# A change to a kernel

A Trainium2 kernel in raw Bass. Each change is traced through the code before it is run; then its result is given, and at the end why.

## The inputs

From the reference program:

~~~python
D_MODEL = 1024
BATCH = 1
SEQ = 512
DEPTH = 2
N_MIXERS = 2
N_META = 16
N_S5_LAYERS = (DEPTH + N_MIXERS - 1) // N_MIXERS
N_ATTN_LAYERS = DEPTH // N_MIXERS
S5_GROUP = 16
S5_GROUPS = D_MODEL // S5_GROUP
S5_STATE = 64
DT_MIN = 1e-3
DT_MAX = 1e-1
DA_HEADS = 8
DA_HEAD_DIM = D_MODEL // DA_HEADS // 2
DA_V_DIM = 2 * DA_HEAD_DIM
ROPE_THETA = 10000.0
Q_BLOCK = 128
D_FF = 256 * ((int(8 * D_MODEL / 3) + 255) // 256)
CONV_WIDTH = 3
EPS = 1e-6
kernel_name = "hybrid_s5_diffattn_convffn"
~~~

The reference program's inputs, by name, type and shape:

~~~text
x: float32 [1, 512, 1024]
meta_tokens: float32 [16, 1024]
norm_mix_gain: float32 [2, 1024]
norm_ffn_gain: float32 [2, 1024]
s5_a_re: float32 [1, 64, 64]
s5_a_im: float32 [1, 64, 64]
s5_log_dt: float32 [1, 64]
s5_b_re: float32 [1, 64, 64, 16]
s5_b_im: float32 [1, 64, 64, 16]
s5_c_re: float32 [1, 64, 16, 64]
s5_c_im: float32 [1, 64, 16, 64]
s5_d: float32 [1, 1024]
s5_w_glu: float32 [1, 1024, 2048]
s5_b_glu: float32 [1, 2048]
attn_w_qkv: float32 [1, 1024, 3072]
attn_lambda: float32 [1, 4, 64]
attn_subln_gain: float32 [1, 128]
attn_w_o: float32 [1, 1024, 1024]
ffn_w_up: float32 [2, 1024, 5632]
ffn_conv_w: float32 [2, 3, 5632]
ffn_conv_b: float32 [2, 5632]
ffn_w_down: float32 [2, 2816, 1024]
final_norm_gain: float32 [1024]
~~~

## The kernel

This version passes the check below. Parts that the changes do not touch are left out, as marked.

~~~python
import math
from contextlib import ExitStack
import numpy as np
import concourse.bass as bass
from concourse import mybir
F32 = mybir.dt.float32
F32R = mybir.dt.float32r
ACT = mybir.ActivationFunctionType
ALU = mybir.AluOpType
AX = mybir.AxisListType
P = 128
D = 1024
CT = D // P
META = 16
SEQ = 512
L = META + SEQ
# ... lines 17 to 19 left out
G, NST, GC = 64, 64, 16
T = 8
NK = L // T
BG = P // GC
HEADS, HD = 8, 64
LAMBDA_INIT = 0.8 - 0.6 * math.exp(-0.3 * 1)
CONV_W, CONV_B, GAIN_MIX, GAIN_FFN, B_GLU, SUBLN = 0, 264, 352, 368, 384, 400
PV_COLS = 401
U_GLU, U_UP0, U_DN0, U_QKV, U_WO, U_UP1, U_DN1, U_END = 0, 16, 60, 84, 108, 116, 160, 184
ALL = ((0, 264), (264, 264))
FROM12 = ((12, 258), (270, 258))
FROM16 = ((16, 256), (272, 256))
# ... lines 32 to 38 stand in the diff
TWO_PI = 2.0 * math.pi
PI_A = 6.28125
PI_B = float(np.float32(round((TWO_PI - PI_A) * 2 ** 21) / 2 ** 21))
PI_C = float(np.float32(TWO_PI - PI_A - PI_B))
PI_MAX = 3.1415925
FREE = 1
def shape_constants():
    eye = np.eye(P, dtype=np.float32)
    swap64 = np.roll(eye, 64, axis=0)
    swap32 = np.zeros((P, P), np.float32)
    for p in range(P):
# ... lines 50 to 62 stand in the diff
    def __call__(self, ins):
        ins.then_inc(self.sem, 1)
        self.k += 1
        self.eng.wait_ge(self.sem, self.base + self.k)
    def enter(self, i, steps):
        self.start, self.steps = self.base + self.k, steps
        self.base, self.k = i * steps + self.start, 0
    def leave(self, rounds):
        assert self.k == self.steps, (self.k, self.steps)
        self.base, self.k = self.start + rounds * self.steps, 0
def build(nc, inp, out):
    ds = bass.ds
    consts = nc.inline_tensor(shape_constants(), name="shape_constants").ap()
    ctx = ExitStack()
    with ctx:
        def sem(name):
            return ctx.enter_context(nc.semaphore(name))
        top = [0]
        def at(name, shape, dt, offset=None):
# ... lines 82 to 90 left out
        O_ACTH = top[0]
# ... lines 92 to 95 left out
        wH = at("wH", [P, 4, 8, P], F32R)
        O_WL = top[0]
        wL = at("wL", [P, 4, 8, P], F32R)
        O_WH = O_WL - 4096
        cst = at("cst", [P, 514], F32)
        PV = at("PV", [P, PV_COLS], F32)
        O_SCR = top[0]
        ones = at("ones", [P, P], F32)
        rstd = at("rstd", [P, L], F32)
# ... lines 105 to 110 left out
        tiny = at("tiny", [P, 640], F32)
# ... lines 112 to 114 left out
        qk = at("qk", [P, 4, L], F32, offset=O_ACTH)
        qk0 = at("qk0", [P, 2 * HEADS, META], F32, offset=O_ACTH + 4 * L)
        O_VTOK = O_ACTH + 4 * L + 2 * HEADS * META
        vtok = at("vtok", [P, NT, D], F32, offset=O_VTOK)
        O_OT = O_VTOK + NT * D
        oH = at("oH", [P, CT, L], F32R, offset=O_OT)
        oL = at("oL", [P, CT, L], F32R, offset=O_OT + CT * L)
        o_att = [O_OT + 2 * CT * L]
        def att(name, shape, dt=F32):
            t = at(name, shape, dt, offset=o_att[0])
            words = int(np.prod(shape[1:])) * mybir.dt.size(dt) // 4
            o_att[0] += -(-words // 8) * 8
            assert o_att[0] <= O_ACTL + FT * L
            return t
# ... lines 129 to 143 stand in the diff
        ytok = at("ytok", [P, SEQ // P, D], F32, offset=O_HG)
        ysq = at("ysq", [P, P], F32, offset=O_HG + 4 * D)
        END = (229344 - WORDS0) // 4
        assert top[0] <= END, (top[0], END)
        ident, swap64, swap32, mask = (cst[:, i * P:(i + 1) * P] for i in range(4))
        sgn, nsgn = cst[:, 512:513], cst[:, 513:514]
        ps = ctx.enter_context(nc.psum_tensor("ps", [P, 8, 512], F32))
        def pspan(slot, spans):
            return ps[:, 2 * slot:2 * slot + 2, 0:spans[0][1]]
        def span(ap, spans):
            t0, w = spans[0]
            return ap[:, t0:t0 + 2 * w].rearrange("p (a b) -> p a b", a=2)
        ps_row = ps[:, :, :].rearrange("p b t -> p (b t)")
        def score_base(i):
# ... lines 158 to 179 stand in the diff
        w_used = sem("w_used")
        glu_w = inp["s5_w_glu"]
        qkv_w, wo_w = inp["attn_w_qkv"], inp["attn_w_o"]
        up_w, down_w = inp["ffn_w_up"], inp["ffn_w_down"]
        def cols(mat, c0, r0=0, nk=8):
            return mat[r0:r0 + nk * P, ds(c0, P)].rearrange("(k p) c -> p k c", p=P)
        def load_unit(sp, n, src, slot, nk=8):
            if not isinstance(n, int) or n >= 2:
                sp.wait_ge(w_lo, n - 1)
            sp.dma_start(raw[:, slot % 2, 0:nk, :], src).then_inc(raw_in[slot % 2], 16)
        def split_hi(act, n, slot, half, nk=8):
            act.wait_ge(raw_in[slot % 2], half * 16 + 16)
            if not isinstance(n, int) or n >= 4:
                act.wait_ge(w_used, n - 3)
            nc.scalar.activation(wH[:, slot, 0:nk], raw[:, slot % 2, 0:nk], ACT.Copy).then_inc(w_hi, 1)
        def split_lo(pool, n, slot, nk=8):
            pool.wait_ge(w_hi, n + 1)
            nc.gpsimd.tensor_tensor(wL[:, slot, 0:nk], raw[:, slot % 2, 0:nk], wH[:, slot, 0:nk].bitcast(F32),
                                    ALU.subtract).then_inc(w_lo, 1)
        def unit_products(pe, n, slot, bank, xH, xL, spans, kt0, nk, first, last, ready=None):
            pe.wait_ge(w_hi, n + 1)
            pe.wait_ge(w_lo, n + 1)
            for k in range(nk):
                kt = kt0 + k
                if ready is not None:
                    ready(kt)
                for w, x, s0, s1 in ((wH, xH, True, False), (wH, xL, False, False), (wL, xH, False, True)):
                    for b, (t0, tw) in enumerate(spans):
                        mm = nc.tensor.matmul(ps[:, bank + b, 0:tw], w[:, slot, k, :], x[:, kt, t0:t0 + tw],
                                              start=first and k == 0 and s0,
                                              stop=last and k == nk - 1 and s1)
            mm.then_inc(w_used, 1)
        O = [O_HG]
        def s5(name, shape, dt=F32):
# ... lines 214 to 272 left out
        eps_col = tiny[:, 0:1]
        nlam = tiny[:, 1:2]
        lam_s = tiny[:, 2:4]
# ... lines 276 to 286 stand in the diff
        lam = tiny[:, 128:384]
        s_const = sem("s_const")
        s_x2 = sem("s_x2")
# ... lines 290 to 328 left out
        h_new = [sem(f"h_new{i}") for i in range(4)]
# ... lines 330 to 360 left out
        rope_ps = sem("rope_ps")
        qk_set = sem("qk_set")
        v_norm = sem("v_norm")
        v_turned = sem("v_turned")
        v_set = sem("v_set")
# ... lines 366 to 372 stand in the diff
        probs_set = sem("probs_set")
        diff_set = sem("diff_set")
        pt_ps = sem("pt_ps")
        at_set = sem("at_set")
        o_ps = sem("o_ps")
        o_set = sem("o_set")
        o_sq = sem("o_sq")
        sub_root = sem("sub_root")
        on_set = sem("on_set")
        ot_ps = sem("ot_ps")
        o_hi = sem("o_hi")
        o_lo = sem("o_lo")
# ... lines 385 to 398 left out
        def normed_x(V, b, par):
            V.tensor_tensor(xn[:, :], xb[:, par].rearrange("k j (g c) -> k g j c", c=GC),
                            ssq[:, 0].unsqueeze(1).unsqueeze(3).broadcast_to([NK, BG, T, GC]), ALU.mult).then_inc(xn_set, 1)
        def input_powers(V, link, F, b, t):
            over = lambda x: x[:, ds(b * BG, BG)].unsqueeze(2).broadcast_to([P, BG, T, GC])
# ... lines 404 to 408 left out
            V.tensor_tensor(F[:, :], F[:, :], t, ALU.add).then_inc(f_set, 1)
        block = ctx.enter_context(nc.Block())
        def ffn_loads(sp, l):
# ... lines 412 to 415 left out
            with sp.Fori(0, 2) as i:
                for c in range(12):
                    kc, nk = c % 3, (8, 8, 6)[c % 3]
# ... lines 419 to 421 left out
        def _(sp):
            sp.dma_start(cst[:, :], consts[:, 0:514]).then_inc(s_const, 16)
            sp.wait_ge(s_an, 96)
            sp.wait_ge(s_bn, 32)
            sp.wait_ge(s_cn, 32)
            sp.wait_ge(s_dt, 16)
            sp.dma_start(X2[0:2], inp["meta_tokens"].rearrange("(k j) d -> k j d", j=T)).then_inc(s_x2, 16)
            sp.dma_start(X2[2:NK], inp["x"][0].rearrange("(k j) d -> k j d", j=T)).then_inc(s_x2, 16)
# ... lines 430 to 436 left out
            def toeplitz(b, par):
                sp.wait_ge(kp_set, b + 1)
# ... lines 439 to 444 left out
            def load_next(b, par):
                sp.wait_ge(xt_ps, b - 1)
                sp.wait_ge(xn_set, b - 1)
# ... lines 448 to 457 left out
            for n in range(2, 16):
                load_unit(sp, n, cols(glu_w[0], (n % 2) * D + (n // 2) * P), n)
            ffn_loads(sp, 0)
# ... lines 461 to 466 stand in the diff
            ffn_loads(sp, 1)
            for t in range(SEQ // P):
                sp.wait_ge(y_out, t + 1)
                sp.dma_start(out[0][t * P:(t + 1) * P, :], ytok[:, t]).then_inc(out_done, 16)
            sp.wait_ge(out_done, 16 * (SEQ // P))
        @block.tensor
        def _(pe):
# ... lines 474 to 602 left out
            def hg_ready(i):
                def ready(kt):
                    pe.wait_ge(hg_hi[i], kt + 1)
                    pe.wait_ge(hg_lo[i], kt + 1)
# ... lines 607 to 616 left out
            def ffn(l, spans, spans_down):
# ... lines 618 to 636 left out
                with pe.Fori(0, 2) as i:
                    for m in range(4):
                        pe.wait_ge(h_new[1 + 2 * l], (i * 4 + (m - 1) if m else i * 3) + FREE)
                        for kc in range(3):
                            def ready(kt):
                                pe.wait_ge(act_hi[l], kt + 1)
                                pe.wait_ge(act_lo[l], kt + 1)
                            nk = (8, 8, 6)[kc]
# ... lines 645 to 650 left out
            def y_transposes(ct, n, m):
                pe.wait_ge(h_new[3], n + FREE)
# ... lines 653 to 659 left out
            def unit_part(n, k0, k1):
                if k0 == 0:
                    pe.wait_ge(w_hi, U_QKV + n + 1)
                    pe.wait_ge(w_lo, U_QKV + n + 1)
                    if n < 2:
                        pe.wait_ge(h_new[1], CT - 1 + n + FREE)
                    elif n > 2:
                        old = n - 3 if n < 5 else n - 2
                        if old % 3 < 2:
                            pe.wait_ge(rope_ps, 2 * (old // 3) + old % 3 + 1)
                        else:
                            pe.wait_ge(v_set, old // 3 + 1 + FREE)
                for k in range(k0, k1):
# ... lines 673 to 675 left out
                    for w, x, s0, s1 in ((wH, hgH, True, False), (wH, hgL, False, False), (wL, hgH, False, True)):
                        for b, (t0, tw) in enumerate(ALL):
                            mm = nc.tensor.matmul(ps[:, unit_bank(n) + b, 0:tw], w[:, n % 4, k, :], x[:, k, t0:t0 + tw],
                                                  start=k == 0 and s0, stop=k == 7 and s1)
                if k1 == 8:
                    mm.then_inc(w_used, 1)
            def v_transposes(h):
                pe.wait_ge(v_norm, h + 1 + FREE)
                bank = unit_bank(3 * h + 2)
# ... lines 685 to 711 stand in the diff
                    mm = masked(1)
                else:
                    piece(0, 0, 400, True)
                    piece(1, 384, nk, False)
                    piece(0, 400, nk, False)
# ... lines 717 to 721 left out
            def turn_head(h):
                pe.wait_ge(on_set, h + 1)
                pe.wait_ge(o_lo, h + FREE)
                if h >= HEADS - 2:
# ... lines 726 to 760 stand in the diff
                    pe.wait_ge(o_set, n)
# ... lines 762 to 768 stand in the diff
                if n + 2 < NS:
# ... lines 770 to 777 stand in the diff
                    unit_part(v_next, 0, 3)
                elif i == 2 and more:
# ... lines 780 to 795 stand in the diff
                elif i == 1 and more:
                    unit_part(v_next, 3, 5)
                elif i == 2 and more:
                    unit_part(v_next, 7, 8)
                    if more_q:
                        unit_part(q_next, 0, 1)
                elif i == 3 and more:
# ... lines 803 to 812 stand in the diff
                unit_part(1, 0, 8)
                unit_part(2, 0, 8)
                unit_part(3, 0, 4)
                v_transposes(0)
                pe.wait_ge(mask_set, 1)
                scores(0)
                unit_part(3, 4, 6)
# ... lines 820 to 839 stand in the diff
            qkv_attention()
            out_projection()
            ffn(1, FROM12, FROM16)
        @block.scalar
        def _(act):
            for s in (v_set, y_sqs):
# ... lines 846 to 849 left out
            act.dma_start(gd[:, 0:T], inp["norm_mix_gain"][0].rearrange("(g c) -> g c", c=GC).unsqueeze(1)
                          .broadcast_to([G, T, GC])).then_inc(s_an, 16)
            act.dma_start(gd[:, T], inp["s5_d"][0].rearrange("(g c) -> g c", c=GC)).then_inc(s_an, 16)
            act.dma_start(sm[:, 0], inp["s5_log_dt"].broadcast_to([P, G])).then_inc(s_dt, 16)
            act.dma_start(Bn[:, 0], inp["s5_b_re"][0].rearrange("g n c -> g (n c)")).then_inc(s_bn, 16)
            act.dma_start(Bn[:, 1], inp["s5_b_im"][0].rearrange("g n c -> g (n c)")).then_inc(s_bn, 16)
            for c, name in enumerate(("s5_c_re", "s5_c_im")):
                act.dma_start(Cn[:, :, c], inp[name][0].rearrange("(t g) c n -> (g c) t n", t=CT)).then_inc(s_cn, 16)
            act.dma_start(lam, inp["attn_lambda"][0].rearrange("a b -> (a b)").unsqueeze(0)
                          .broadcast_to([P, 4 * HD])).then_inc(lam_in, 16)
            cw = inp["ffn_conv_w"].rearrange("l j (t p) -> (l j t) p", p=P)
            rows = lambda a: a.rearrange("l (t p) -> (l t) p", p=P)
            for t, r0, src in ((0, 0, cw[0:P]), (1, 0, cw[P:2 * P]), (2, 0, cw[2 * P:264]),
# ... lines 863 to 865 left out
                act.dma_start(vstage[r0:r0 + src.shape[0], t], src).then_inc(s_vec, 16)
            act.wait_ge(ones_set, 1)
            act.wait_ge(s_dt, 16)
            nc.scalar.activation(sm[:, 1], sm[:, 0], ACT.Exp).then_inc(pro_act_dt, 1)
# ... lines 870 to 900 left out
            for j in range(T):
                nc.scalar.activation(junk[0:NK], X2[:, j], ACT.Square,
                                     accum_out=ssq[:, 0, j:j + 1]).then_inc(act_seq, 1)
# ... lines 904 to 968 left out
            def round_hg(i, ct, gain, new):
                act.wait_ge(h_new[new[0]], new[1] + FREE)
                nc.scalar.activation(hgH[:, ds(ct, 1)], hT[:, ds(ct, 1)], ACT.Copy,
                                     scale=PV[:, ds(gain, 1)]).then_inc(hg_hi[i], 1)
            def glu():
# ... lines 974 to 976 left out
                with act.Fori(0, 4) as i:
                    for q in range(2):
# ... lines 979 to 983 left out
                        nc.scalar.activation(span(cg, ALL), gate, ACT.Sigmoid,
                                             bias=PV[:, ds(i * 2 + (B_GLU + 8 + q), 1)]).then_inc(glu_sig, 1)
                        round_hg(0, i * 2 + q, i * 2 + (GAIN_FFN + q), (0, i * 2 + (q + 1)))
            def root(i):
                act.wait_ge(stat_ps[i], 1)
                nc.scalar.activation(span(sqt, ALL), ps[:, STAT[i]:STAT[i] + 2, 0:264], ACT.Sqrt, bias=eps_col,
                                     scale=1.0 / D).then_inc(stat_sqrt[i], 1)
            def ffn(l, spans, t0):
# ... lines 992 to 1009 left out
                else:
                    act.wait_ge(w_used, nd)
# ... lines 1012 to 1017 left out
                    act.wait_ge(y_set, CT + 1 + FREE)
                    nc.scalar.activation(yrt, ytot, ACT.Sqrt, bias=eps_col, scale=1.0 / D).then_inc(y_root, 1)
            def out_squares(n):
                act.wait_ge(y_set, n + 1 + FREE)
                for t in range(SEQ // P):
                    if n + t:
                        act.wait_ge(y_sqs, 4 * n + t + FREE)
                    ins = nc.scalar.activation(ysq[:, :], ps[:, n % 2, t * P:(t + 1) * P], ACT.Square,
                                               accum_out=ysum[:, 4 * n + t:4 * n + t + 1])
                    ins.then_inc(y_sqs, 1)
            def rope_swap(n):
                r = 2 * (n // 3) + n % 3
                act.wait_ge(w_used, U_QKV + n + 1)
                if r >= 2:
                    act.wait_ge(qk_set, r + FREE)
                turned_half = rope_at[r % 2][1]
                for q in range(4):
                    p = 32 * (q ^ 1)
                    ins = nc.scalar.activation(span(turned_half[32 * q:32 * q + 32], ALL),
                                               ps[p:p + 32, unit_bank(n):unit_bank(n) + 2, 0:264], ACT.Copy,
                                               scale=1.0 if n % 3 else -SCALE)
                ins.then_inc(rope_sw, 1)
            def split_next(n):
                split_hi(act, U_QKV + n + 4, n % 4, (U_QKV + n + 4) // 2)
            def v_out(h):
                act.wait_ge(v_turned, h + 1 + FREE)
                b = unit_bank(3 * h + 2)
                o = slice(h * P, (h + 1) * P)
# ... lines 1046 to 1098 stand in the diff
                nc.scalar.activation(identB[:, :], ident, ACT.Copy)
                nc.scalar.activation(maskB[:, :], mask, ACT.Copy).then_inc(mask_set, 1)
                rope_swap(0)
                split_next(0)
                rope_swap(1)
                split_next(1)
                split_next(2)
                v_out(0)
# ... lines 1107 to 1113 stand in the diff
                head_out(HEADS - 1)
            def out_projection():
                with act.Fori(0, 2) as i:
                    for m in range(4):
                        split_hi(act, i * 4 + (U_WO + 4 + m), m, i * 2 + (U_WO // 2 + 2 + m // 2))
# ... lines 1119 to 1122 left out
            nc.scalar.activation(lam_e, lam_s, ACT.Exp).then_inc(lam_exp, 1)
# ... lines 1124 to 1127 left out
        def _(dve):
# ... lines 1129 to 1243 left out
            def kernel_diagonal(b):
                dve.wait_ge(k_copied, b + 1)
                k0 = Kp[:, :, 7 * GC:8 * GC]
# ... lines 1247 to 1330 left out
            def ffn(l, spans, spans_down, t0):
# ... lines 1332 to 1372 left out
                else:
                    with dve.Fori(0, 2) as i:
                        link.enter(i, 0)
                        for m in range(4):
                            n = i * 4 + m
                            dve.wait_ge(w_used, i * 12 + (nd + 3 * m + 3))
# ... lines 1379 to 1383 left out
                            V.tensor_tensor((cg, cv)[m % 2][:, 0:SEQ].rearrange("p (a b) -> p a b", a=2), h,
                                            pspan(2 + m % 2, spans_down), ALU.add).then_inc(h_new[3], 1)
# ... lines 1386 to 1389 left out
                    dve.wait_ge(y_sqs, 4 * CT + FREE)
                    V.tensor_reduce(ytot, ysum.rearrange("p (n t) -> p t n", t=4), AX.X, ALU.add).then_inc(y_set, 1)
                    dve.wait_ge(y_root, 1)
                    link(V.reciprocal(yinv, yrt))
                    dve.wait_ge(y_set, CT + 1 + FREE)
# ... lines 1395 to 1403 left out
            def rope(n):
                h, j = n // 3, n % 3
                dve.wait_ge(rope_sw, 2 * h + j + 1)
                V.scalar_tensor_tensor(span(rope_at[j][0], ALL), pspan(unit_bank(n) // 2, ALL), 1.0 if j else -SCALE,
                                       span(cs[:, 0], ALL), ALU.mult, ALU.mult).then_inc(rope_ps, 1)
# ... lines 1409 to 1422 stand in the diff
                link(V.reciprocal(inv[:, i], esum))
                link(V.tensor_scalar(ratio, esum[:, 0:1], inv[:, i, 1:2], nlam, ALU.mult, ALU.mult))
# ... lines 1425 to 1511 stand in the diff
                link(V.reciprocal(rstd[:, :], sqt[:, :]))
                V.tensor_tensor(cs[:, :], cs[:, :], rstd[:, :].unsqueeze(1).broadcast_to([P, 2, L]),
                                ALU.mult).then_inc(qk_set, 1)
                dve.wait_ge(qk_set, 1 + FREE)
                dve.wait_ge(lam_exp, 1)
                link(V.tensor_tensor(nlam, lam_e[:, 1:2], lam_e[:, 0:1], ALU.subtract))
                link(V.tensor_scalar(nlam, nlam, LAMBDA_INIT, None, ALU.subtract))
                link(V.tensor_scalar(sub_gain, PV[:, SUBLN:SUBLN + 1], 1.0 - LAMBDA_INIT, None, ALU.mult))
                rope(0)
                rope(1)
                norm_v(0)
                maxima(0)
# ... lines 1524 to 1530 stand in the diff
                with dve.Fori(0, 2) as i:
                    for m in range(4):
                        n = i * 4 + m
# ... lines 1534 to 1540 stand in the diff
                h = span(hT[:, ds(ct, 1)].rearrange("p a t -> p (a t)"), spans)
                V.tensor_tensor(h, h, pspan(2 + m % 2, spans), ALU.add).then_inc(h_new[1 + 2 * l], 1)
            glu()
            ffn(0, ALL, ALL, 0)
# ... lines 1545 to 1548 left out
            V.tensor_reduce(lam_s, t, AX.X, ALU.add).then_inc(lam_sum, 1)
# ... lines 1550 to 1553 left out
        def _(pool):
# ... lines 1555 to 1654 left out
            def rope(n):
                h, j = n // 3, n % 3
                straight, turned_half = rope_at[j]
                pool.wait_ge(rope_ps, 2 * h + j + 1)
                link(V.tensor_tensor(turned_half, turned_half, cs[:, 1], ALU.mult))
                V.tensor_tensor(qk[:, 2 * j + h % 2], straight, turned_half, ALU.add)
                V.tensor_tensor(qk0[:, j * HEADS + h], straight[:, 0:META], turned_half[:, 0:META],
                                ALU.add).then_inc(qk_set, 1)
# ... lines 1663 to 1668 stand in the diff
                        rope(n)
                    split_lo(pool, U_QKV + 4 + n, n % 4)
                    if n and n % 3 == 0:
# ... lines 1672 to 1698 left out
~~~

## The check

Each version is built for the chip and then run in the instruction-level simulator with its race detector on. The run must end, and the outputs must be finite and agree with the reference within bounds. A version can fail by a data race, a semaphore race, a deadlock, NaN or inf, wrong values, a read of memory that it has not written, or a refusal by the build. The simulator fills memory that was never written with NaN and refuses most reads of bytes that still belong to an earlier tile.

## Change 1, to the kernel above

~~~diff
--- before.py
+++ after.py
@@ -32,7 +32,18 @@
 TILES = ((0, META),) + tuple((META + P * i, P) for i in range(SEQ // P))
 NT = len(TILES)
 NQ = NT - 1
-NS = HEADS * NQ
+NS = HEADS * NQ + 1
+FIRST_STEP = (HEADS - 1) * NQ
+def step_of(h, i):
+    return h * NQ + i + (h == HEADS - 1)
+def place_of(s):
+    if s == FIRST_STEP:
+        return HEADS - 1, NQ
+    return (s // NQ, s % NQ) if s < FIRST_STEP else (HEADS - 1, s - 1 - FIRST_STEP)
+def n_keys(i):
+    return P if i == NQ else sum(TILES[i + 1])
+def n_tiles(i):
+    return 1 if i == NQ else i + 2
 SCALE = HD ** -0.5
 WORDS0 = 16512
 MAGIC = 1.5 * 2.0 ** 23
@@ -50,13 +61,14 @@
         swap32[p ^ 32, p] = 1.0
     q, k = np.arange(P)[:, None], np.arange(P)[None, :]
     mask = np.where(k <= q, 0.0, 2.0 ** 100).astype(np.float32)
+    first_mask = np.where((k <= q) & (k // META == q // META), 0.0, 2.0 ** 100).astype(np.float32)
     sign = np.where(np.arange(P) < 64, 1.0, -1.0).astype(np.float32)[:, None]
     half = HD // 2
     inv = (10000.0 ** (-np.arange(half, dtype=np.float32) / np.float32(half))).astype(np.float32)
     ang = (np.arange(L, dtype=np.float32)[None, :] * inv[:, None]).astype(np.float32)
     cos = np.tile(np.cos(ang), (4, 1)).astype(np.float32)
     sin = np.tile(np.concatenate([-np.sin(ang), np.sin(ang)]), (2, 1)).astype(np.float32)
-    return np.concatenate([eye, swap64, swap32, mask, sign, -sign, cos, sin], axis=1)
+    return np.concatenate([eye, swap64, swap32, mask, sign, -sign, cos, sin, first_mask], axis=1)
 class Chain:
     def __init__(self, eng, sem):
         self.eng, self.sem, self.base, self.k = eng, sem, 0, 0
@@ -129,15 +141,12 @@
         Pb = att("Pb", [P, 2, L])
         Ab = att("Ab", [P, L])
         AT = att("AT", [P, NT, P])
-        Ob = att("Ob", [P, 2, NQ, P])
-        On = att("On", [P, NQ, P])
-        S0 = att("S0", [META, 2, HEADS, META])
-        P0 = att("P0", [META, 2, HEADS, META])
-        A0 = att("A0", [META, HEADS, META])
-        AT0 = att("AT0", [META, HEADS, META])
-        O0 = att("O0", [META, HEADS, P])
-        ON0 = att("ON0", [META, HEADS, P])
-        f0 = att("f0", [META, 128])
+        Ob = att("Ob", [P, 2, NQ + 1, P])
+        On = att("On", [P, NQ + 1, P])
+        v0T = att("v0T", [P, HEADS, META])
+        V0 = att("V0", [P, P])
+        mask0 = att("mask0", [P, P])
+        mask0B = att("mask0B", [P, P], mybir.dt.bfloat16)
         identB = att("identB", [P, P], mybir.dt.bfloat16)
         maskB = att("maskB", [P, P], mybir.dt.bfloat16)
         osq = att("osq", [P, P])
@@ -158,22 +167,24 @@
             return (112, 640) if i == NQ - 1 else (0, 512)
         def score_row(i, c):
             b = score_base(i)[c]
-            return ps_row[:, b:b + sum(TILES[i + 1])]
+            return ps_row[:, b:b + n_keys(i)]
         def score_rows(i):
             b0, b1 = score_base(i)
-            return ps_row[:, b0:2 * b1 - b0].rearrange("p (c k) -> p c k", c=2)[:, :, 0:sum(TILES[i + 1])]
+            return ps_row[:, b0:2 * b1 - b0].rearrange("p (c k) -> p c k", c=2)[:, :, 0:n_keys(i)]
         def probs_at(i):
             b = 2 * 512 + 384 if i == NQ - 1 else 3 * 512
-            return ps_row[:, b:b + (i + 2) * P]
+            return ps_row[:, b:b + n_tiles(i) * P]
         def out_at(i):
-            return ps[:, 3, 384:512] if i < 2 else ps[:, 2, 0:P]
+            return ps[:, 3, 384:512] if i < 2 or i == NQ else ps[:, 2, 0:P]
         def turned(h):
-            return ps[:, 2 if h < HEADS - 2 else h - (HEADS - 2)]
+            return ps[:, 2 if h < HEADS - 2 else (0, 3)[h - (HEADS - 2)]]
         vt = u[:, 0, 2:2 + L]
         def unit_bank(n):
             return 2 if n == 2 else 4 + 2 * ((n + (n > 2)) % 2)
         rope_at = (cv[:, :], cg[:, :]), (sqt[:, :], u[:, 1, 2:2 + L])
-        first_row = ps[:, 5, 0:HEADS * META].rearrange("p (h q) -> p h q", q=META)
+        first_row = ps[:, 1, 0:P].rearrange("p (h q) -> p h q", q=META)
+        def wo_bank(n):
+            return (6, 4, 0, 2)[n % 4]
         raw_in = [sem(f"raw_in{i}") for i in range(2)]
         w_hi = sem("w_hi")
         w_lo = sem("w_lo")
@@ -276,11 +287,8 @@
         lam_e = tiny[:, 4:6]
         mn, esum = tiny[:, 8:10], tiny[:, 12:14]
         ratio = tiny[:, 14:15]
-        inv = tiny[:, 16:24].rearrange("p (i c) -> p i c", c=2)
-        hsq, hrt, hinv = (tiny[:, 32:36], tiny[:, 24:28]), tiny[:, 40:44], tiny[:, 48:52]
-        by_c = lambda t: t.rearrange("p (c h) -> p c h", c=2)
-        mn0, sum0, inv0 = by_c(f0[:, 0:16]), by_c(f0[:, 16:32]), by_c(f0[:, 32:48])
-        ratio0, sq0, rt0, rinv0 = (f0[:, k:k + 8] for k in (48, 56, 64, 72))
+        inv = tiny[:, 16:26].rearrange("p (i c) -> p i c", c=2)
+        hsq, hrt, hinv = (tiny[:, 32:37], tiny[:, 58:63]), tiny[:, 40:45], tiny[:, 48:53]
         sub_gain = tiny[:, 56:57]
         ysum = tiny[:, 64:96]
         ytot, yrt, yinv = tiny[:, 96:100], tiny[:, 100:104], tiny[:, 104:108]
@@ -366,7 +374,7 @@
         v_zero = sem("v_zero")
         mask_set = sem("mask_set")
         head_in = sem("head_in")
-        first = sem("first")
+        mask0_in = sem("mask0_in")
         sc_ps = sem("sc_ps")
         row_ps = sem("row_ps")
         max_set = sem("max_set")
@@ -461,6 +469,9 @@
             sp.dma_start(cs[:, :].rearrange("p a t -> p (a t)"), consts[:, 514:514 + 2 * L]).then_inc(cs_in, 16)
             for n in range(3 * HEADS):
                 load_unit(sp, U_QKV + n, cols(qkv_w[0], (n % 3) * D + (n // 3) * P), n % 4)
+                if n == 4:
+                    sp.wait_ge(w_used, U_QKV)
+                    sp.dma_start(mask0[:, :], consts[:, 514 + 2 * L:514 + 2 * L + P]).then_inc(mask0_in, 16)
             with sp.Fori(0, 2) as i:
                 for c in range(4):
                     load_unit(sp, i * 4 + (U_WO + c), cols(wo_w[0], i * (4 * P) + c * P), c)
@@ -685,27 +696,34 @@
                 for t, (t0, tn) in enumerate(TILES):
                     o = ps[0:tn, bank + 1, 0:P] if t == 0 else ps[:, bank, (t - 1) * P:t * P]
                     mm = nc.tensor.transpose(o, vt[:, t0:t0 + tn], ident)
+                if h == HEADS - 1:
+                    mm = nc.tensor.transpose(ps[:, bank + 1, P:2 * P], v0T[:, :].rearrange("p h q -> p (h q)"), ident)
                 mm.then_inc(v_turned, 1)
             def scores(n):
-                h, i = n // NQ, n % NQ
-                q0, nq = TILES[i + 1]
-                nk = q0 + nq
+                h, i = place_of(n)
+                nk = n_keys(i)
+                q0 = 0 if i == NQ else TILES[i + 1][0]
                 if n:
                     pe.wait_ge(probs_set, n)
-                if i == 0:
+                if i == 0 or i == NQ:
                     pe.wait_ge(qk_set, 2 * h + 3 + FREE)
                 if i == NQ - 1 and h >= 2:
                     pe.wait_ge(o_lo, h - 1 + FREE)
-                q, k = qk[:, h % 2], qk[:, 2 + h % 2]
+                if i == NQ:
+                    pe.wait_ge(mask_set, 2)
+                    by_row = qk0[:, :].rearrange("p n q -> p (n q)")
+                    q, k = by_row[:, 0:P], by_row[:, P:2 * P]
+                else:
+                    q, k = qk[:, h % 2], qk[:, 2 + h % 2]
                 half = [slice(HD * c, HD * c + HD) for c in range(2)]
                 base = score_base(i)
                 def piece(c, a, b, stop):
                     return nc.tensor.matmul(ps_row[:, base[c] + a:base[c] + b], q[half[c], q0:nk], k[half[c], a:b],
                                             start=True, stop=stop)
                 def masked(c):
-                    return nc.tensor.matmul(ps_row[:, base[c] + q0:base[c] + nk], identB[:, :], maskB[:, :],
+                    return nc.tensor.matmul(ps_row[:, base[c] + q0:base[c] + nk], identB[:, :], (mask0B if i == NQ else maskB)[:, :],
                                             start=False, stop=True)
-                if i < NQ - 1:
+                if i != NQ - 1:
                     piece(0, 0, nk, False)
                     piece(1, 0, nk, False)
                     masked(0)
@@ -726,35 +744,11 @@
                     pe.wait_ge(probs_set, NS)
                 for t in range(NQ):
                     mm = nc.tensor.transpose(turned(h)[:, t * P:(t + 1) * P], On[:, t], ident)
+                if h == HEADS - 2:
+                    mm = nc.tensor.transpose(ps[:, 1, 0:P], On[:, NQ], ident)
                 mm.then_inc(ot_ps, 1)
-            def first_scores():
-                pe.wait_ge(qk_set, 2 * HEADS + 1 + FREE)
-                for h in range(HEADS):
-                    for c in range(2):
-                        half = slice(HD * c, HD * c + HD)
-                        o = ps[0:META, 6 + c, h * META:(h + 1) * META]
-                        nc.tensor.matmul(o, qk0[half, h], qk0[half, HEADS + h], start=True, stop=False)
-                        mm = nc.tensor.matmul(o, identB[:, 0:META], maskB[:, 0:META], start=False, stop=True)
-                mm.then_inc(first, 1)
-            def first_turned():
-                pe.wait_ge(first, 4)
-                for h in range(HEADS):
-                    mm = nc.tensor.transpose(ps[0:META, 7, h * META:(h + 1) * META], A0[:, h],
-                                             ident[0:META, 0:META])
-                mm.then_inc(first, 1)
-            def first_output():
-                pe.wait_ge(first, 6)
-                for h in range(HEADS):
-                    mm = nc.tensor.matmul(ps[0:META, 4 + h // 4, (h % 4) * P:(h % 4 + 1) * P], AT0[:, h],
-                                          vtok[0:META, 0, h * P:(h + 1) * P], start=True, stop=True)
-                mm.then_inc(first, 1)
-            def first_back():
-                pe.wait_ge(first, 10)
-                for h in range(HEADS):
-                    mm = nc.tensor.transpose(ps[:, 5, h * META:(h + 1) * META], ON0[:, h], ident[0:META, 0:META])
-                mm.then_inc(first, 1)
-            def attend(h, i):
-                n = h * NQ + i
+            def attend(n):
+                h, i = place_of(n)
                 q_next, k_next, v_next = 3 * (h + 2), 3 * (h + 1) + 1, 3 * (h + 1) + 2
                 more, more_q = h + 1 < HEADS, h + 2 < HEADS
                 if n:
@@ -762,7 +756,7 @@
                 else:
                     pe.wait_ge(v_set, 1 + FREE)
                 pe.wait_ge(diff_set, n + 1)
-                for t in range(i + 2):
+                for t in range(n_tiles(i)):
                     k0 = TILES[t][0]
                     mm = nc.tensor.transpose(probs_at(i)[:, t * P:(t + 1) * P], Ab[:, k0:k0 + P], ident)
                 mm.then_inc(pt_ps, 1)
@@ -770,8 +764,9 @@
                     scores(n + 2)
                 if i == 0 and h >= 2:
                     turn_head(h - 2)
-                if n == NS - 2:
+                if n == NS - 1:
                     turn_head(HEADS - 2)
+                wo_parts(n, 0)
                 if i == 0 and more:
                     unit_part(k_next, 0, 4)
                 elif i == 1 and more:
@@ -780,16 +775,14 @@
                     unit_part(v_next, 5, 7)
                 elif i == 3 and more_q:
                     unit_part(q_next, 1, 5)
-                if n == NS - NQ:
-                    first_turned()
-                if n == NS - NQ + 2:
-                    first_back()
-                if i == 0:
+                if i == 0 or i == NQ:
                     pe.wait_ge(v_set, h + 1 + FREE)
+                if n == NS - 2:
+                    pe.wait_ge(probs_set, NS)
                 pe.wait_ge(at_set, n + 1)
-                for t in range(i + 2):
-                    mm = nc.tensor.matmul(out_at(i), AT[:, t, :], vtok[:, t, h * P:(h + 1) * P],
-                                          start=t == 0, stop=t == i + 1)
+                for t in range(n_tiles(i)):
+                    values = V0[:, :] if i == NQ else vtok[:, t, h * P:(h + 1) * P]
+                    mm = nc.tensor.matmul(out_at(i), AT[:, t, :], values, start=t == 0, stop=t == n_tiles(i) - 1)
                 mm.then_inc(o_ps, 1)
                 if i == 0 and more:
                     unit_part(k_next, 4, 8)
@@ -803,10 +796,35 @@
                     v_transposes(h + 1)
                     if more_q:
                         unit_part(q_next, 5, 8)
-                if n == NS - NQ - 2:
-                    first_scores()
-                if n == NS - NQ:
-                    first_output()
+                wo_parts(n, 1)
+            parts = {(FIRST_STEP - 1, 0): (0, 0, 2), (FIRST_STEP - 1, 1): (0, 2, 3),
+                     (FIRST_STEP, 0): (0, 3, 4), (FIRST_STEP, 1): (0, 4, 5),
+                     (FIRST_STEP + 1, 0): (1, 0, 2), (FIRST_STEP + 1, 1): (1, 2, 3),
+                     (FIRST_STEP + 2, 0): (1, 3, 5), (FIRST_STEP + 2, 1): (0, 5, 6),
+                     (FIRST_STEP + 3, 0): (1, 5, 6)}
+            def wo_parts(n, late):
+                if (n, late) not in parts:
+                    return
+                unit, k0, k1 = parts[n, late]
+                if k0 == 0:
+                    pe.wait_ge(w_hi, U_WO + unit + 1)
+                    pe.wait_ge(w_lo, U_WO + unit + 1)
+                    if unit == 0:
+                        pe.wait_ge(rope_ps, 2 * (HEADS - 1) + 2)
+                    else:
+                        pe.wait_ge(v_set, HEADS + FREE)
+                wo_products(unit, range(k0, k1), ALL, start=k0 == 0)
+            def wo_products(unit, kts, spans, start=False, stop=False):
+                for kt in kts:
+                    pe.wait_ge(o_hi, kt + 1)
+                    pe.wait_ge(o_lo, kt + 1 + FREE)
+                    for w, x, s0, s1 in ((wH, oH, True, False), (wH, oL, False, False), (wL, oH, False, True)):
+                        for b, (t0, tw) in enumerate(spans):
+                            mm = nc.tensor.matmul(ps[:, wo_bank(unit) + b, 0:tw], w[:, unit % 4, kt, :],
+                                                  x[:, kt, t0:t0 + tw],
+                                                  start=start and kt == kts[0] and s0,
+                                                  stop=stop and kt == kts[-1] and s1)
+                return mm
             def qkv_attention():
                 unit_part(0, 0, 8)
                 stat_products(1)
@@ -820,20 +838,28 @@
                 scores(1)
                 unit_part(3, 6, 8)
                 for n in range(NS):
-                    attend(n // NQ, n % NQ)
+                    attend(n)
             def out_projection():
-                def ready(kt):
-                    if kt == 0:
-                        pe.wait_ge(first, 13)
-                    if kt == HEADS - 1:
-                        turn_head(HEADS - 1)
-                    pe.wait_ge(o_hi, kt + 1)
-                    pe.wait_ge(o_lo, kt + 1 + FREE)
-                for n in range(CT):
-                    if n >= 4:
+                last = HEADS - 1
+                pe.wait_ge(o_lo, last + FREE)
+                pe.wait_ge(w_hi, U_WO + 3)
+                pe.wait_ge(w_lo, U_WO + 3)
+                wo_products(2, range(5), ALL, start=True)
+                turn_head(last)
+                wo_products(2, range(5, last), ALL)
+                for n in range(2):
+                    wo_products(n, (last - 1,), ALL)
+                    wo_products(n, range(last - 1), ((0, META),))
+                for n in range(3):
+                    wo_products(n, (last,), ALL, stop=True).then_inc(w_used, 1)
+                for n in range(3, CT):
+                    pe.wait_ge(w_hi, U_WO + n + 1)
+                    pe.wait_ge(w_lo, U_WO + n + 1)
+                    if n == 3:
+                        pe.wait_ge(o_set, NS)
+                    else:
                         pe.wait_ge(h_new[2], n - 3 + FREE)
-                    unit_products(pe, U_WO + n, n % 4, 2 * ((n + 2) % 4), oH, oL, ALL, 0, 8, True, True,
-                                  ready if n == 0 else None)
+                    wo_products(n, range(HEADS), ALL, start=True, stop=True).then_inc(w_used, 1)
                 pe.wait_ge(h_new[2], CT - 2 + FREE)
             glu()
             ffn(0, ALL, ALL)
@@ -1046,53 +1072,58 @@
                 if h == 0:
                     act.wait_ge(v_zero, 1)
                 nc.scalar.activation(vtok[:, 1:NT, o], ps[:, b].rearrange("p (t c) -> p t c", c=P), ACT.Copy)
-                nc.scalar.activation(vtok[0:META, 0:1, o], ps[0:META, b + 1:b + 2, 0:P], ACT.Copy).then_inc(v_set, 1)
+                ins = nc.scalar.activation(vtok[0:META, 0:1, o], ps[0:META, b + 1:b + 2, 0:P], ACT.Copy)
+                if h == HEADS - 1:
+                    ins = nc.scalar.activation(V0[:, :], ps[:, b + 1, P:2 * P], ACT.Copy)
+                ins.then_inc(v_set, 1)
             def exponentials(n):
-                i = n % NQ
+                i = place_of(n)[1]
                 act.wait_ge(max_set, n + 1)
-                nk = sum(TILES[i + 1])
+                nk = n_keys(i)
                 for c in range(2):
                     ins = nc.scalar.activation(Pb[:, c, 0:nk], score_row(i, c), ACT.Exp, bias=mn[:, c:c + 1],
                                                scale=-1.0, accum_out=esum[:, c:c + 1])
                 ins.then_inc(probs_set, 1)
-            def attend(h, i):
-                n = h * NQ + i
+            def attend(n):
+                h, i = place_of(n)
                 more = h + 1 < HEADS
+                if n == 2 * NQ:
+                    act.wait_ge(mask0_in, 16)
+                    nc.scalar.activation(mask0B[:, :], mask0[:, :], ACT.Copy).then_inc(mask_set, 1)
                 if i < 2 and more:
                     rope_swap(3 * (h + 1) + i)
                     split_next(3 * (h + 1) + i)
                 if n + 2 < NS:
                     exponentials(n + 2)
-                if n == NS - NQ - 1:
-                    act.wait_ge(first, 2)
-                    nc.scalar.activation(P0[:, :], S0[:, :], ACT.Exp, scale=-1.0).then_inc(first, 1)
-                if n == NS - NQ + 1:
-                    act.wait_ge(first, 8)
-                    nc.scalar.activation(rt0, sq0, ACT.Sqrt, bias=eps_col[0:META], scale=1.0 / P).then_inc(first, 1)
-                if n == NS - NQ + 2:
-                    act.wait_ge(first, 11)
-                    nc.scalar.activation(oH[:, :, 0:META], first_row, ACT.Copy, scale=sub_gain).then_inc(first, 1)
+                if n == NS - 3:
+                    head_root(HEADS - 2)
+                if n == NS - 1:
+                    head_out(HEADS - 2)
                 act.wait_ge(o_set, n + 1)
                 if n:
                     act.wait_ge(o_sq, n)
-                nc.scalar.activation(osq[:, :], Ob[:, h % 2, i], ACT.Square,
-                                     accum_out=hsq[h % 2][:, i:i + 1]).then_inc(o_sq, 1)
+                par = 0 if i == NQ else h % 2
+                nc.scalar.activation(osq[:, :], Ob[:, par, i], ACT.Square,
+                                     accum_out=hsq[par][:, i:i + 1]).then_inc(o_sq, 1)
                 if i == 0 and h >= 2:
                     head_out(h - 2)
-                if n == NS - 2:
-                    head_out(HEADS - 2)
-                if i == 0 and h:
+                if i == 0 and h and more:
                     head_root(h - 1)
                 if i == 2 and more:
                     split_next(3 * (h + 1) + 2)
                 if i == 3 and more:
                     v_out(h + 1)
             def head_root(h):
-                act.wait_ge(o_sq, (h + 1) * NQ)
-                nc.scalar.activation(hrt, hsq[h % 2], ACT.Sqrt, bias=eps_col, scale=1.0 / P).then_inc(sub_root, 1)
+                act.wait_ge(o_sq, step_of(h, NQ - 1) + 1 + (h == HEADS - 2))
+                nt = NQ + (h == HEADS - 2)
+                nc.scalar.activation(hrt[:, 0:nt], hsq[h % 2][:, 0:nt], ACT.Sqrt, bias=eps_col,
+                                     scale=1.0 / P).then_inc(sub_root, 1)
             def head_out(h):
                 act.wait_ge(ot_ps, h + 1 + FREE)
-                nc.scalar.activation(oH[:, h, META:L], turned(h), ACT.Copy, scale=sub_gain).then_inc(o_hi, 1)
+                ins = nc.scalar.activation(oH[:, h, META:L], turned(h), ACT.Copy, scale=sub_gain)
+                if h == HEADS - 2:
+                    ins = nc.scalar.activation(oH[:, :, 0:META], first_row, ACT.Copy, scale=sub_gain)
+                ins.then_inc(o_hi, 1)
             def qkv_attention():
                 root(1)
                 act.wait_ge(w_used, U_QKV)
@@ -1107,7 +1138,7 @@
                 exponentials(0)
                 exponentials(1)
                 for n in range(NS):
-                    attend(n // NQ, n % NQ)
+                    attend(n)
                 act.wait_ge(qk_set, 2 * HEADS + 1 + FREE)
                 act.dma_start(fgain[:, :], inp["final_norm_gain"].unsqueeze(0).broadcast_to([P, D])).then_inc(fgain_in, 16)
                 head_root(HEADS - 1)
@@ -1409,14 +1440,15 @@
             def norm_v(h):
                 dve.wait_ge(w_used, U_QKV + 3 * h + 3)
                 dve.wait_ge(v_turned, h + FREE)
+                V.tensor_tensor(v0T[:, h], ps[:, unit_bank(3 * h + 2), 0:META], rstd[:, 0:META], ALU.mult)
                 V.tensor_tensor(span(vt, ALL), pspan(unit_bank(3 * h + 2) // 2, ALL), span(rstd, ALL),
                                 ALU.mult).then_inc(v_norm, 1)
             def maxima(n):
                 dve.wait_ge(sc_ps, n + 1)
-                V.tensor_reduce(mn, score_rows(n % NQ), AX.X, ALU.min).then_inc(max_set, 1)
+                V.tensor_reduce(mn, score_rows(place_of(n)[1]), AX.X, ALU.min).then_inc(max_set, 1)
             def difference(n):
-                i = n % NQ
-                nk = sum(TILES[i + 1])
+                i = place_of(n)[1]
+                nk = n_keys(i)
                 dve.wait_ge(probs_set, n + 1)
                 if n:
                     dve.wait_ge(pt_ps, n)
@@ -1425,87 +1457,51 @@
                 V.scalar_tensor_tensor(Ab[:, 0:nk], Pb[:, 1, 0:nk], ratio, Pb[:, 0, 0:nk],
                                        ALU.mult, ALU.add).then_inc(diff_set, 1)
                 dve.wait_ge(diff_set, n + 1)
-            def attend(h, i):
-                n = h * NQ + i
+            def attend(n):
+                h, i = place_of(n)
+                more = h + 1 < HEADS
                 dve.wait_ge(pt_ps, n + 1)
                 if n:
                     dve.wait_ge(o_ps, n)
-                V.tensor_copy(AT[:, 0:i + 2], probs_at(i).rearrange("p (t q) -> p t q", q=P)).then_inc(at_set, 1)
+                V.tensor_copy(AT[:, 0:n_tiles(i)], probs_at(i).rearrange("p (t q) -> p t q", q=P)).then_inc(at_set, 1)
                 if n + 1 < NS:
                     difference(n + 1)
-                if i < 2 and h + 1 < HEADS:
+                if i < 2 and more:
                     rope(3 * (h + 1) + i)
-                if i == 3 and h + 1 < HEADS:
+                if i == 3 and more:
                     norm_v(h + 1)
-                if n == NS - NQ - 1:
-                    first_centred()
-                if n == NS - NQ + 1:
-                    first_squares()
                 if n + 2 < NS:
                     maxima(n + 2)
+                if n == NS - 2:
+                    head_norm(HEADS - 2)
+                if n == NS - 1:
+                    head_rest(HEADS - 2)
                 dve.wait_ge(o_ps, n + 1)
                 if n:
                     dve.wait_ge(o_sq, n)
-                V.tensor_scalar(Ob[:, h % 2, i], out_at(i), inv[:, i, 0:1], None, ALU.mult).then_inc(o_set, 1)
-                if i == 1 and h:
+                V.tensor_scalar(Ob[:, 0 if i == NQ else h % 2, i], out_at(i), inv[:, i, 0:1], None,
+                                ALU.mult).then_inc(o_set, 1)
+                if i == 1 and h and more:
                     head_norm(h - 1)
                 if i == 0 and h >= 2:
                     head_rest(h - 2)
-                if n == NS - 2:
-                    head_rest(HEADS - 2)
-                if n == NS - NQ - 1:
-                    first_difference()
-                if n == NS - NQ:
-                    first_copied()
-                if n == NS - NQ + 1:
-                    first_norm()
-                if n == NS - NQ + 2:
-                    first_rest()
             def head_norm(h):
                 dve.wait_ge(sub_root, h + 1)
-                dve.wait_ge(o_set, (h + 1) * NQ)
+                dve.wait_ge(o_set, step_of(h, NQ - 1) + 1 + (h == HEADS - 2))
                 dve.wait_ge(ot_ps, h + FREE)
-                link(V.reciprocal(hinv, hrt))
-                V.tensor_tensor(On[:, :], Ob[:, h % 2], hinv.unsqueeze(2).broadcast_to([P, NQ, P]),
+                nt = NQ + (h == HEADS - 2)
+                link(V.reciprocal(hinv[:, 0:nt], hrt[:, 0:nt]))
+                V.tensor_tensor(On[:, 0:nt], Ob[:, h % 2, 0:nt], hinv[:, 0:nt].unsqueeze(2).broadcast_to([P, nt, P]),
                                 ALU.mult).then_inc(on_set, 1)
                 dve.wait_ge(on_set, h + 1)
             def head_rest(h):
                 dve.wait_ge(o_hi, h + 1)
-                V.scalar_tensor_tensor(oL[:, h, META:L], turned(h), sub_gain, oH[:, h, META:L].bitcast(F32),
-                                       ALU.mult, ALU.subtract).then_inc(o_lo, 1)
-            def over(t, n):
-                return t.unsqueeze(len(t.shape)).broadcast_to([*t.shape, n])
-            def first_centred():
-                dve.wait_ge(first, 1)
-                s0 = ps[0:META, 6:8, 0:HEADS * META].rearrange("p c (h k) -> p c h k", k=META)
-                link(V.tensor_reduce(mn0, s0, AX.X, ALU.min))
-                V.tensor_tensor(S0[:, :], s0, over(mn0, META), ALU.subtract).then_inc(first, 1)
-            def first_difference():
-                dve.wait_ge(first, 3)
-                link(V.tensor_reduce(sum0, P0[:, :], AX.X, ALU.add))
-                link(V.reciprocal(inv0, sum0))
-                link(V.tensor_tensor(ratio0, sum0[:, 0], inv0[:, 1], ALU.mult))
-                link(V.tensor_scalar(ratio0, ratio0, nlam[0:META], None, ALU.mult))
-                link(V.tensor_tensor(A0[:, :], P0[:, 1], over(ratio0, META), ALU.mult))
-                V.tensor_tensor(A0[:, :], A0[:, :], P0[:, 0], ALU.add).then_inc(first, 1)
-            def first_copied():
-                dve.wait_ge(first, 5)
-                V.tensor_copy(AT0[:, :], ps[0:META, 7, 0:HEADS * META]
-                              .rearrange("p (h q) -> p h q", q=META)).then_inc(first, 1)
-            def first_squares():
-                dve.wait_ge(first, 7)
-                o = ps[0:META, 4:6].rearrange("p a (h c) -> p (a h) c", c=P)
-                link(V.tensor_tensor(O0[:, :], o, over(inv0[:, 0], P), ALU.mult))
-                link(V.tensor_tensor(ON0[:, :], O0[:, :], O0[:, :], ALU.mult))
-                V.tensor_reduce(sq0, ON0[:, :], AX.X, ALU.add).then_inc(first, 1)
-            def first_norm():
-                dve.wait_ge(first, 9)
-                link(V.reciprocal(rinv0, rt0))
-                V.tensor_tensor(ON0[:, :], O0[:, :], over(rinv0, P), ALU.mult).then_inc(first, 1)
-            def first_rest():
-                dve.wait_ge(first, 12)
-                V.scalar_tensor_tensor(oL[:, :, 0:META], first_row, sub_gain, oH[:, :, 0:META].bitcast(F32),
-                                       ALU.mult, ALU.subtract).then_inc(first, 1)
+                ins = V.scalar_tensor_tensor(oL[:, h, META:L], turned(h), sub_gain, oH[:, h, META:L].bitcast(F32),
+                                             ALU.mult, ALU.subtract)
+                if h == HEADS - 2:
+                    ins = V.scalar_tensor_tensor(oL[:, :, 0:META], first_row, sub_gain, oH[:, :, 0:META].bitcast(F32),
+                                                 ALU.mult, ALU.subtract)
+                ins.then_inc(o_lo, 1)
             def qkv_attention():
                 dve.wait_ge(stat_sqrt[1], 1)
                 dve.wait_ge(cs_in, 16)
@@ -1524,7 +1520,7 @@
                 difference(0)
                 maxima(1)
                 for n in range(NS):
-                    attend(n // NQ, n % NQ)
+                    attend(n)
                 head_norm(HEADS - 1)
                 head_rest(HEADS - 1)
             def out_projection():
@@ -1534,7 +1530,7 @@
                         dve.wait_ge(w_used, n + (U_WO + 1))
                         V.tensor_tensor(span(hT[:, ds(n, 1)].rearrange("p a t -> p (a t)"), ALL),
                                         span(hT[:, ds(n, 1)].rearrange("p a t -> p (a t)"), ALL),
-                                        pspan((m + 2) % 4, ALL), ALU.add).then_inc(h_new[2], 1)
+                                        pspan(wo_bank(m) // 2, ALL), ALU.add).then_inc(h_new[2], 1)
                         split_gain(2, n, i * 4 + (GAIN_FFN + 8 + m), n + 1)
             def add_down(l, ct, used, m, spans):
                 dve.wait_ge(w_used, used)
@@ -1663,6 +1659,8 @@
             def qkv():
                 clear_sum(1)
                 pool.wait_ge(w_used, U_QKV)
+                V.memset(oH[:, :, 0:META].bitcast(F32), 0.0)
+                V.memset(oL[:, :, 0:META].bitcast(F32), 0.0)
                 V.memset(vtok[:, 0], 0.0).then_inc(v_zero, 1)
                 for n in range(3 * HEADS):
                     if n == 0 or n % 3 == 1:
~~~

### Trace

1. Hunks in order.
- `NS` 32→33, with `step_of`, `place_of`, `n_keys`, `n_tiles`.
- `first_mask` appended to the constants.
- `att` buffers: `Ob`/`On` grow; `v0T`, `V0`, `mask0`, `mask0B` appear; eight `*0` buffers go.
- `out_at`, `turned`, `first_row`, `wo_bank`: PSUM banks 0-7.
- `tiny` columns of `inv`, `hsq`, `hrt`, `hinv`; `first` is replaced by `mask0_in`.
- SP: DMA of `mask0`.
- PE: extra transposes, the `i == NQ` step, `wo_parts`, `wo_products`, new `out_projection`.
- ACT: `V0`, `mask0B`, moved `head_root`/`head_out`.
- DVE: `v0T`, moved norm/rest, `wo_bank` in the add.
- Pool: memsets of the META columns of `oH`/`oL`.

2. Numbering. FIRST_STEP = 28. Steps 0..27 are heads 0..6, step 28 is (7,4), and steps 29..32 are (7,0..3). `step_of(7,3)` = 32 and `step_of(6,3)` = 27. These agree.

3. Space. Removed words: Ob 1024, On 512, S0 256, P0 256, A0 128, AT0 128, O0 1024, ON0 1024, f0 128, in all 4480. Added: 1280+640+128+128+128+64 = 2368. It shrinks. In `tiny`: inv 16..25, hsq 32..36 and 58..62, hrt 40..44, hinv 48..52, sub_gain 56, ysum from 64. Nothing printed overlaps.

4. Meaning of step 28. `by_row[:, 0:P]` is the q of 8 heads × 16 rows, and 128:256 is k, matching `qk0[:, j * HEADS + h]`. `first_mask` keeps k<=q inside one group of 16. Scores are negated, so 2^100 gives exp = 0. `V0` is the transpose of `v0T` (channel × (h,q)), so its row (h,k) holds head h's values. `On[:, NQ]` transposed gives (channel, (h q)), which is `first_row`. The arithmetic holds.

5. Is `qk0` complete at `scores(28)`, issued in attend(26)? The wait is 2*7+3+1 = 18. The rotation tables bring `qk_set` to 2, and 16 rope increments bring it to 18. Closed.

6. `mask0`. SP waits `w_used` 84 after loading unit 88. Unit 88's own wait is w_lo 87, whose split_hi needed w_used 84, so no cycle exists. ACT waits `mask0_in` 16 at step 8, and its second `mask_set` increment makes 2. PE waits `mask_set` 2 in attend(26). The DMA reads columns 514+2L to 514+2L+128, exactly the appended block. Closed.

7. `v0T`/`V0`. Every `norm_v(h)` writes `v0T[:, h]` before the instruction with `v_norm`; DVE is strict FIFO and PE waits `v_norm` 9. Unit 23 has `unit_bank` 4, so the new transpose fills bank 5, columns 128:256, beside 0:128 of the earlier one. ACT copies it before `v_set` reaches 9, and step 28 waits `v_set` h+1+FREE = 9. Closed.

8. PSUM at steps 26-32.
- Scores 28 use banks 0,1 after `probs_set` 28, so exponentials(27) have read 112..1168.
- Step 28 has probs in bank 3 0:128 and output in bank 3 384:512, after `at_set` 29. Step 29 transposes into bank 3 only after `o_set` 29.
- turn_head(5) in attend(29) writes bank 2 after `o_set` 29; scores(32) then waits `o_lo` 7, which head_rest(5) raises at the end of DVE step 29.
- Step 31 writes bank 2 0:128 where scores(32) lay. The moved `pe.wait_ge(probs_set, NS)` covers the exponentials, issued in ACT attend(30), and these follow maxima(32).
- turn_head(6) in attend(32) writes banks 0 and 1 after `probs_set` 33.

9. Early output projection. Unit 0 takes banks 6,7. Unit 22 has `unit_bank` 6, its ACT reads precede `rope_sw`, and `rope_ps` 16 covers the DVE read. Unit 1 takes banks 4,5 after `v_set` 9, which covers norm_v(7) and v_out(7). Weights: split_next(20) at step 22 and 21..23 at steps 24..26 give w_hi 112; the slots 0..3 are freed by w_used 105..108, the last at PE step 26. Pool's n = 20..23 give w_lo 109..112. Step 27 waits 109. No cycle.

10. Parts. Unit 0 covers kt 0-1, 2, 3, 4, 5; unit 1 covers 0-1, 2, 3-4, 5. The first part alone has start, in both banks, so later products accumulate, as the Trainium skill's PSUM page states for a set has_written bit. kt 5 at (30,1) needs `o_hi` 6 and `o_lo` 7, both from step 29. Unit 2 takes 0..4, 5..6, 7. Units 0 and 1 then take kt 6 and 7.

11. Are the META columns counted once? In the early parts they are Pool's zeros. Later `wo_products(n, range(last - 1), ((0, META),))` adds kt 0..5 of columns 0:16; kt 6 comes after `o_lo` 8 and so uses real values. Once each.

12. Who orders the zeros? Three memsets on Pool, with `v_zero` on the last. Each Q7 is FIFO, and completion needs every core, so the earlier two are done. ACT waits `v_zero` in v_out(0), and PE waits `v_set` 2. The overwrite in head_out(6) waits `ot_ps` 8, raised by PE after the last early product (31,0); the Trainium skill's tensor page has MATMULs complete in program order. The DVE write of `oL` follows `o_hi` 7. Could memset through `bitcast(F32)` be refused as feeding an F32R matmul? The Trainium skill does not say; the residual risk stays in the weight.

13. Norms. head_root(6), ACT step 30, waits `o_sq` 29, already reached at step 28; hsq[0] columns 0..4 are head 6 plus the first tile. head_norm(6), DVE step 31, waits `sub_root` 7, `o_set` 29 and `ot_ps` 7, and turn_head(5) gave the last at step 29. ACT step 30 needs only maxima(32), which DVE issues in its step 30. `Ob[:, 0]` is free of head 7, which uses parity 1. head_root(7) rewrites `hrt` after head_out(6), which depends on `on_set` 7. Closed.

14. Step 32 for deadlock. PE transposes, turns head 6 (on_set 7, o_lo 7, probs 33), then waits `at_set` 33. DVE copies AT, then head_rest(6) waits `o_hi` 7. ACT head_out(6) waits `ot_ps` 8. PE has already passed that point, so all proceed.

15. `out_projection`. `o_lo` 8 frees banks 0,1 for unit 2. turn_head(7) writes bank 3 after `on_set` 8, long after step 32's AT copy. kt 7 waits `o_hi` 8 and `o_lo` 9. Unit 3 takes banks 2,3 after `o_set` 33. Unit 4 takes bank 6 after `h_new[2]` 2, unit 5 bank 4 after 3. DVE's `wo_bank(m) // 2` is 3, 2, 0, 1. `w_used` gets eight increments, in order. The final wait of 7 leaves units 6 and 7 in banks 0-3, as the old formula did. ACT's split for unit 4 waits w_used 109, given by unit 0. Closed.

16. Shared small operands. `inv[:, 4]`, `esum` and `mn` keep the order difference(n+1), maxima(n+2), exponentials(n+2). The waits on `first` went with every increment of it in the printed lines.

17. Nothing traced fails. The riskiest access is the real META write over zeros that PE has been reading, closed by `act.wait_ge(ot_ps, h + 1 + FREE)`. The forecast is a pass, with the left-out lines and the F32 memset into an F32R tile as the remaining doubt.

Verdict before the run: it passes the check (chance of passing: 84 in 100).

### Result

The version passed the check. It also gave the right result on a Trainium2 chip.

## Why change 1 passed

A near version failed with a data race:

~~~text
PsumBankConflict: PSUM bank conflict (core 0): PE WRITE(ps) and the earlier Activation READ(ps) both use PSUM bank 2, partitions 0-31, and nothing orders them: the earlier instruction is Activation instruction #515 and engine PE is only synchronized with Activation instructions through #513.
Prior Instruction I-7345 : ACT Activation out=[dt.float32@Pb_75_set+528:[[1056, 128], [1, 528]], dt.float32@tiny_67_set+13:[[640, 128], [1, 1]]] in=[dt.float32@ps_set+640:[[4096, 128], [1, 528]], dt.float32@tiny_67_set+9:[[640, 128], [1, 1]], -1, 0] func=ActivationFunctionType.Exp  update:S[probs_set]++1
[cut]
~~~

From that version to this one:

~~~diff
--- before.py
+++ after.py
@@ -778,4 +778,6 @@
                 if i == 0 or i == NQ:
                     pe.wait_ge(v_set, h + 1 + FREE)
+                if n == NS - 2:
+                    pe.wait_ge(probs_set, NS)
                 pe.wait_ge(at_set, n + 1)
                 for t in range(n_tiles(i)):
~~~

The tightest spot is PSUM bank 2 near the end. The near message names `ACT Activation`, `func=ActivationFunctionType.Exp`, reading `ps_set+640` for 528 columns. That is words 640 to 1167, so its last 144 words lie in bank 2. This is the second half of `exponentials(32)`. The PE write is the output product of step 31 (head 7, i = 2), where `out_at(2)` is `ps[:, 2, 0:P]`: it is the first PE write to bank 2 after the place where the repair puts its wait.

In earlier heads, `scores(n + 2)` at i = 2 waits `probs_set` n + 2, which covers the Exp of i = 3. At step 31 no `scores(33)` exists. The old kernel was covered at its step 30 by `turn_head(HEADS - 2)`, whose `pe.wait_ge(probs_set, NS)` preceded the product. The change moves that call to `n == NS - 1`, one step too late for this purpose.

The added `if n == NS - 2:` with `pe.wait_ge(probs_set, NS)` asks for all 33 increments before the product. These lines are the whole difference from the near version, and they come before the write. ACT reaches `exponentials(32)` in its step 30 once `maxima(32)` is done, so the wait can be met.

The rule comes from the message and from the PSUM page of the Trainium skill: engines must be ordered per bank and quadrant.

The trace in hindsight. The forecast was right. Step 8 decided it, naming the bank 2 overlap and the wait.

Step 1 is false in "eight `*0` buffers go": the diff removes seven, `S0`, `P0`, `A0`, `AT0`, `O0`, `ON0` and `f0`.

Step 6 is false in "whose split_hi needed w_used 84": w_lo 87 ends with unit 86, whose split waits 83.

Step 8 is false in "The moved `pe.wait_ge(probs_set, NS)`": the wait is added, and `turn_head` keeps its own.

Step 13 is false in "ACT step 30 needs only maxima(32)": that step also waits `o_set` 31 and `o_sq` 30, though after `head_root`.

None of the four changes the outcome. The run settles step 12's doubt, since the build accepts the `bitcast(F32)` memsets. The separate chip run gave the right result.

To carry over. When a call that contains a wait is moved to a later step, list which accesses in the steps between relied on that wait, especially in the last steps, where the regular wait in `scores(n + 2)` no longer runs.
